# A change to a kernel

A Trainium2 kernel in Tile. Each change is traced through the code before it is run; then its result is given, and at the end why.

## The inputs

From the reference program:

~~~python
D_MODEL = 2048
BATCH = 1
SEQ = 256
DEPTH = 1
GRID_W = 64
CTX_LEN = 256
D_MIX = D_MODEL
D_RWKV = D_MIX // 2
RWKV_HEAD = 64
N_RWKV_HEADS = D_RWKV // RWKV_HEAD
DECAY_LORA = 64
AAA_LORA = 64
GATE_LORA = 160
D_S5 = D_MIX - D_RWKV
S5_GROUP = 16
N_S5_GROUPS = D_S5 // S5_GROUP
S5_STATE = 64
D_FF = 5632
N_MOD = 6
RMS_EPS = 1e-6
LNX_EPS = 64e-5
RWKV_SIZES = (D_RWKV, D_RWKV, D_RWKV, GATE_LORA, DECAY_LORA, DECAY_LORA, AAA_LORA, AAA_LORA)
RWKV_IN = 3 * D_RWKV + GATE_LORA + 2 * DECAY_LORA + 2 * AAA_LORA
N_IN = RWKV_IN + D_S5
kernel_name = "hybrid_rwkv7_s5_prefix_dit_block"
_first_inputs = setup_inputs
_narrow_inputs = setup_inputs
~~~

The reference program's inputs, by name, type and shape:

~~~text
x: float32 [1, 256, 2048]
c: float32 [1, 2048]
ctx: float32 [1, 256, 2048]
c_ctx: float32 [2048]
mod_w: float32 [1, 2048, 12288]
mod_b: float32 [1, 12288]
norm_mix_g: float32 [1, 2048]
w_in: float32 [1, 2048, 4512]
shift_mu: float32 [1, 2, 3488]
rwkv_w0: float32 [1, 2, 1024]
rwkv_w_up: float32 [1, 2, 64, 1024]
rwkv_a0: float32 [1, 2, 1024]
rwkv_a_up: float32 [1, 2, 64, 1024]
rwkv_g_up: float32 [1, 160, 1024]
rwkv_k_k: float32 [1, 1024]
rwkv_k_a: float32 [1, 1024]
rwkv_r_k: float32 [1, 16, 64]
lnx_w: float32 [1, 1024]
lnx_b: float32 [1, 1024]
s5_a_re: float32 [1, 2, 64, 64]
s5_a_im: float32 [1, 2, 64, 64]
s5_log_step: float32 [1, 2, 64]
s5_b_re: float32 [1, 2, 64, 64, 16]
s5_b_im: float32 [1, 2, 64, 64, 16]
s5_c_re: float32 [1, 2, 64, 16, 64]
s5_c_im: float32 [1, 2, 64, 16, 64]
s5_d: float32 [1, 1024]
s5_glu_w: float32 [1, 1024, 1024]
s5_glu_b: float32 [1, 1024]
w_out: float32 [1, 2048, 2048]
norm_ffn_g: float32 [1, 2048]
ffn_w_up: float32 [1, 2048, 11264]
ffn_conv_w: float32 [1, 3, 5632]
ffn_conv_b: float32 [1, 5632]
ffn_w_down: float32 [1, 5632, 2048]
final_norm_g: float32 [2048]
~~~

## The kernel

This version passes the check below. Parts that the changes do not touch are left out, as marked.

~~~python
from contextlib import ExitStack, contextmanager
import numpy as np
import concourse.bacc as _bacc
import concourse.bass as bass
import concourse.tile as tile
from concourse import mybir
from concourse.bass_utils import run_bass_kernel_spmd
F32 = mybir.dt.float32
F32R = mybir.dt.float32r
I32 = mybir.dt.int32
AF = mybir.ActivationFunctionType
ALU = mybir.AluOpType
PSUM = bass.MemoryType.PSUM
D, T, H, FF = 2048, 512, 16, 5632
NP, NF = 8, 44
LN_DECAY = -float(np.exp(-0.5))
# ... lines 17 to 29 left out
CON = {"ident": (0, 128), "blk": (128, 128), "strict": (256, 64), "incl": (320, 64),
# ... lines 31 to 122 left out
class Body:
    def __init__(self, ctx, tc, A, out, dbg=None):
# ... lines 125 to 128 left out
        self.const = ctx.enter_context(tc.tile_pool(name="const", bufs=1))
# ... lines 130 to 133 left out
    def c(self, name):
        o, w = CON[name]
        return self.con[:, o:o + w]
# ... lines 137 to 140 left out
        pool = self.tc.tile_pool(name="ps" + "".join(banks), bufs=2, space=PSUM, side=side)
# ... lines 142 to 148 left out
    def bank(self, tag, dt=F32):
# ... lines 150 to 163 left out
    def weights(self, src, nk, w=128):
# ... lines 165 to 169 left out
        nc.scalar.activation(out=hi, in_=raw, func=AF.Copy)
        nc.vector.tensor_tensor(out=lo, in0=raw, in1=hi.bitcast(F32), op=ALU.subtract)
        return hi, lo
    def split(self, src, hi, lo):
        nc = self.nc
        nc.scalar.activation(out=hi, in_=src, func=AF.Copy)
        nc.vector.tensor_tensor(out=lo, in0=src, in1=hi.bitcast(F32), op=ALU.subtract)
    def product(self, out, parts, nk):
        n = 0
        for k in range(nk):
            whi, wlo, xhi, xlo = parts(k)
            for a, b in ((whi, xhi), (whi, xlo), (wlo, xhi)):
                mm = self.nc.tensor.matmul(out, lhsT=a, rhs=b, start=(n == 0), stop=(n == 3 * nk - 1))
                if n == 0:
                    self.behind(mm)
                n += 1
        return mm.ins.name
    def start(self, hp, first, parts, more):
# ... lines 188 to 199 left out
        nc.scalar.activation(out=th, in_=ccf, func=AF.Tanh, scale=0.5)
# ... lines 201 to 208 left out
        self.kah = self.const.tile([128, 8], F32, name="kah")
        nc.vector.tensor_scalar(out=self.kah, in0=self.v("ka"), scalar1=0.5, scalar2=None, op0=ALU.mult)
        self.kac = self.const.tile([128, 8], F32, name="kac")
        nc.vector.tensor_scalar(out=self.kac, in0=self.v("ka"), scalar1=-0.5, scalar2=1.0, op0=ALU.mult, op1=ALU.add)
# ... lines 213 to 220 left out
        with tc.tile_pool(name="tokp", bufs=1, side="left") as tp, tc.tile_pool(name="modp", bufs=3, side="left") as mp:
# ... lines 222 to 228 left out
            for b in range(5):
# ... lines 230 to 234 left out
                for i, nq in parts:
                    if nq == b:
# ... lines 237 to 240 left out
                        nc.scalar.activation(out=t, in_=job["ps"], func=AF.Copy)
# ... lines 242 to 244 left out
    def modulate(self, tok, b, mp):
# ... lines 246 to 251 left out
        for j in range(4):
# ... lines 253 to 255 left out
            for i, lo, hi in ((1, 0, 256), (0, 256, 512)):
                nc.scalar.activation(out=tok[:, k, lo:hi], in_=tok[:, k, lo:hi], func=AF.Identity,
                                     scale=g1[:, j, i:i + 1], bias=self.mod[:, k, i:i + 1])
            nc.vector.tensor_copy(out=self.hhi[:, k], in_=tok[:, k])
            nc.vector.tensor_tensor(out=self.hlo[:, k], in0=tok[:, k], in1=self.hhi[:, k].bitcast(F32),
                                    op=ALU.subtract)
# ... lines 262 to 274 left out
    def inverse_rms_steps(self, acc, nt, nfeat, eps):
        nc = self.nc
        nb = nt // 128
        ps = self.bank("m")
# ... lines 279 to 286 left out
        for j in range(nb):
            dg = self.sm.tile([128, 128], F32, tag="diag", name="diag")
            nc.vector.tensor_scalar(out=dg, in0=self.c("ident"), scalar1=y[:, j:j + 1], scalar2=None, op0=ALU.mult)
# ... lines 290 to 293 left out
    def mod_steps(self, src, chunk, mp, tag, n=4, tag2="m", bufs=3, wtag="modw"):
        nc = self.nc
        ps = self.bank(tag)
# ... lines 297 to 308 left out
        row = self.sm.tile([128, 512], F32, tag="modrow", name="modrow", bufs=1)
        nc.scalar.activation(out=row, in_=ps, func=AF.Copy)
        pt = self.bank(tag2)
        for j in range(4):
            nc.tensor.matmul(pt[:, 2 * j:2 * j + 2], lhsT=row[:, 128 * j:128 * j + 128], rhs=self.c("msel"),
                             start=True, stop=True)
        nc.vector.tensor_tensor(out=self.mod[:, chunk:chunk + 4],
                                in0=pt[:, 0:8].rearrange("p (k i) -> p k i", i=2),
# ... lines 317 to 332 left out
    def behind(self, mm):
        if self.pace is not None:
            self.tc.add_manual_dep(mm.ins, self.pace, mybir.DependencyInfo(mybir.DependencyClass.NoSync,
# ... lines 336 to 349 left out
    def shift(self, ps, i, q, lo=0, rows=128):
        nc = self.nc
        n = T - lo
        nc.scalar.activation(out=q, in_=ps[0:rows, 0:n], func=AF.Identity, scale=self.mu0[0:rows, i:i + 1])
        o = VEC["mu"][0] + 2 * i
        for side in range(2):
            s = self.vec[0:rows, o + side:o + side + 1]
            a, b = (slice(1, None), slice(0, -1)) if side == 0 else (slice(0, -1), slice(1, None))
# ... lines 358 to 379 left out
        self.nc.vector.tensor_tensor(out=part, in0=part, in1=job["ps"], op=ALU.add)
        return part
    def projected(self, p, j, ps=None):
# ... lines 383 to 387 left out
        q = self.rp.tile([128, T - lo], F32, tag="kvr"[j], name="kvr"[j], bufs=2)
# ... lines 389 to 391 left out
        ps = yield from self.win_steps(27 + jj)
        self.s5_inputs(jj, ps, pool)
    def gates(self):
# ... lines 395 to 397 left out
        for i, s, rows, mi in ((2, self.sgd, 128, 2), (None, self.sgd2, 32, 27)):
            ps = yield from self.win_steps(i, 256, rows)
            self.shift(ps, mi, s, 256, rows)
            nc.scalar.activation(out=s, in_=s, func=AF.Tanh, scale=0.5)
            nc.vector.tensor_scalar(out=s, in0=s, scalar1=0.5, scalar2=0.5, op0=ALU.mult, op1=ALU.add)
            yield
    def broadcast_heads(self, ps, rn, nb):
        with self.apart():
            for j in range(nb):
                for h in range(2):
                    self.nc.tensor.matmul(ps[64 * h:64 * h + 64, 128 * j:128 * j + 128],
                                          lhsT=rn[:, 2 * j + h:2 * j + h + 1].to_broadcast([128, 64]),
                                          rhs=self.c("ident"), start=True, stop=True)
    def head_sums(self, x, nb, scale, eps, clamp=None, tag="m"):
        nc = self.nc
        ps = self.bank(tag)
        with self.apart():
            for j in range(nb):
                nc.tensor.matmul(ps[:, 2 * j:2 * j + 2], lhsT=x[:, 128 * j:128 * j + 128], rhs=self.c("hsel"),
                                 start=True, stop=True)
        ss = self.sm.tile([128, 2 * nb], F32, tag="hs" + tag, name="hs")
        if clamp is not None:
            nc.vector.tensor_scalar(out=ss, in0=ps[:, 0:2 * nb], scalar1=clamp, scalar2=None, op0=ALU.max)
        else:
            nc.vector.tensor_scalar(out=ss, in0=ps[:, 0:2 * nb], scalar1=scale, scalar2=eps, op0=ALU.mult, op1=ALU.add)
        return self.rsqrt(ss, [128, 2 * nb], tag=tag)
    @staticmethod
    def own(t, s):
        w = OWN[s]["w"]
        return (t[:, 0:1280] if s == 0 else t[:, 1280:3328]).rearrange("p (c n) -> p c n", n=w), OWN[s]
    def rev(self, ap, d):
        v = ap.rearrange("p (s t) -> p s t", s=2)
        return v[:, :, ::-1] if d else v
    def prep(self, p):
        nc, rp = self.nc, self.rp
        while (p, 2) not in self.q:
            yield
        k, v, r = (self.q[p, j] for j in range(3))
        lup = rp.tile([128, 2, 128], F32, tag="lup", name="lup", bufs=1)
        nc.sync.dma_start(out=lup, in_=self.A["lup"][:, p, 0:2])
        P = self.pair[p] = {"p": p, "k": k, "v": v, "r": r, "lup": lup, "dir": []}
        sq = rp.tile([128, T], F32, tag="bt", name="sq", bufs=1)
        nc.scalar.activation(out=sq, in_=k, func=AF.Square, scale=self.v("kk", p))
        yield
        rn = self.head_sums(sq, 4, None, None, clamp=1e-24, tag="l")
        yield
        ps = self.bank("l")
        self.broadcast_heads(ps, rn, 4)
        kk = P["kk"] = rp.tile([128, T], F32, tag="kkn", name="kkn", bufs=1)
        nc.vector.scalar_tensor_tensor(out=kk, in0=k, scalar=self.v("kk", p), in1=ps, op0=ALU.mult, op1=ALU.mult)
        yield
        rk = rp.tile([128, 256], F32, tag="rk", name="rk", bufs=1)
        nc.vector.scalar_tensor_tensor(out=rk, in0=r, scalar=self.v("rk", p), in1=k[:, 256:512],
                                       op0=ALU.mult, op1=ALU.mult)
        ps = self.bank("l")
        nc.tensor.matmul(ps[:, 0:256], lhsT=self.c("blk"), rhs=rk, start=True, stop=True)
        bon = rp.tile([128, 256], F32, tag="rk", name="bon", bufs=1)
        nc.vector.tensor_tensor(out=bon, in0=v[:, 256:512], in1=ps[:, 0:256], op=ALU.mult)
        P["bon"] = self.tc.dram_tile([128, 256], F32, name="bon%d" % p)
        nc.sync.dma_start(out=P["bon"], in_=bon)
        yield
    def factors(self, p, d):
        nc, rp, P = self.nc, self.rp, self.pair[p]
        k, r, kk, lup = P["k"], P["r"], P["kk"], P["lup"]
        rows = slice(64 * d, 64 * d + 64)
        seg = "p (s t) -> p s t"
        ch = "p (c t) -> p c t"
        ps = self.bank("l")
        nc.tensor.matmul(ps, lhsT=lup[rows, 0], rhs=self.twd[rows], start=True, stop=True)
        sg = rp.tile([128, T], F32, tag="sg", name="sg", bufs=1)
        nc.scalar.activation(out=sg.rearrange(seg, s=2), in_=self.rev(ps, d), func=AF.Tanh, scale=0.5,
                             bias=self.w0h[:, 8 * d + p:8 * d + p + 1])
        yield
        ps = self.bank("l")
        nc.tensor.matmul(ps, lhsT=lup[rows, 1], rhs=self.ad[rows], start=True, stop=True)
        ta = rp.tile([128, T], F32, tag="ta", name="ta", bufs=1)
        nc.scalar.activation(out=ta.rearrange(seg, s=2), in_=self.rev(ps, d), func=AF.Tanh, scale=0.5,
                             bias=self.a0h[:, 8 * d + p:8 * d + p + 1])
        yield
        nc.vector.tensor_scalar(out=sg, in0=sg, scalar1=0.5, scalar2=0.5, op0=ALU.mult, op1=ALU.add)
        cs = rp.tile([128, T], F32, tag="cs", name="cs", bufs=1)
        for s in range(2):
# ... lines 480 to 487 stand in the diff
        nc.scalar.activation(out=cs, in_=cs, func=AF.Exp, scale=-LN_DECAY)
        dinv = cs
        yield
        kkv = self.rev(kk, d)
# ... lines 492 to 499 stand in the diff
        for s in range(2):
            X, o = self.own(t, s)
            for h, hr in (("E", slice(0, 64)), ("O", slice(64, 128))):
                nc.vector.tensor_tensor(out=X[hr, :, o[h]:o[h] + 64],
                                        in0=sg[hr, 256 * s:256 * s + 256].rearrange(ch, t=64),
                                        in1=kkv[hr, s].rearrange(ch, t=64), op=ALU.mult)
        rv = r[:, ::-1] if d else r
# ... lines 507 to 518 stand in the diff
        nc, rp, P = self.nc, self.rp, self.pair[p]
        v = P["v"]
        t, BK = P["dir"][d]
        i = 2 * (p % 2) + d
        if i == 0:
            self.AD = self.rs.tile([128, 32, 32], F32, tag="AD", name="AD", bufs=1)
            self.L21 = self.rs.tile([128, 32, 32], F32, tag="L21", name="L21", bufs=2)
        seg = "p (s t) -> p s t"
        ch = "p (c t) -> p c t"
        if d:
            vr = rp.tile([128, T], F32, tag="vr", name="vr", bufs=1)
            nc.scalar.activation(out=vr.rearrange(seg, s=2), in_=self.rev(v, 1), func=AF.Copy)
            v = vr
        ps = self.bank("m").rearrange("p (c v) -> p c v", v=64)
        with self.apart():
            for c in range(8):
                for h in range(2):
                    a, b = (0, 64) if h == 0 else (64, 0)
                    nc.tensor.matmul(ps[b:b + 64, c], lhsT=v[a:a + 64, 64 * c:64 * c + 64],
                                     rhs=self.c("ident")[a:a + 64, a:a + 64], start=True, stop=True)
        for s in range(2):
            X, o = self.own(t, s)
            nc.scalar.activation(out=X[:, :, o["V"]:o["V"] + 64], in_=ps[:, 4 * s:4 * s + 4], func=AF.Copy)
        yield
        u0 = 8 * i
        strict = self.c("strict").unsqueeze(1).to_broadcast([128, 4, 64])
        incl = self.c("incl").unsqueeze(1).to_broadcast([128, 4, 64])
        for s in range(2):
            X, o = self.own(t, s)
            pss = [self.bank("g") for h in range(2)]
            with self.apart():
                for c in range(4):
                    w = 64 if s == 0 else 128
# ... lines 552 to 558 stand in the diff
            for h in range(2):
                q0 = 64 * h
                other = slice(64 - q0, 128 - q0)
                x0 = o["EO"[h]]
                pv = pss[h].rearrange("p (c n) -> p c n", n=128)
                la, lr = (0, 64) if (s == 0 or h == 0) else (64, 0)
                u = u0 + 4 * s
                for b in range(2):
                    qr = slice(q0 + 32 * b, q0 + 32 * b + 32)
                    nc.scalar.activation(out=self.AD[qr, :, u:u + 4].rearrange("p t u -> p u t"),
                                         in_=pv[qr, :, la + 32 * b:la + 32 * b + 32], func=AF.Copy)
                qr = slice(q0, q0 + 32)
                nc.scalar.activation(out=self.L21[qr, u:u + 4], in_=pv[qr, :, la + 32:la + 64], func=AF.Copy)
                nc.vector.tensor_tensor(out=X[other, :, x0:x0 + 64], in0=pv[other, :, la:la + 64],
                                        in1=strict[other], op=ALU.mult)
                if s == 1:
                    g0 = o["G"] + 64 * h
                    nc.vector.tensor_tensor(out=X[:, :, g0:g0 + 64], in0=pv[:, :, lr:lr + 64], in1=incl, op=ALU.mult)
                yield
# ... lines 578 to 588 stand in the diff
            self.od_[key] = self.tc.dram_tile([8, 128, (1280, 2048)[s]], F32, name="own%d%d" % key)
        return self.od_[key]
    def solve(self, bt, AD, L21):
        nc, rp = self.nc, self.rs
        AU = rp.tile([128, 32, 32], F32, tag="AU", name="AU", bufs=1)
        flat = "p a b -> p (a b)"
        nc.vector.transpose(out=AU.rearrange(flat), in_=AD.rearrange(flat))
        TM = rp.tile([128, 32, 32], F32, tag="TM", name="TM", bufs=1)
        yield
        nc.gpsimd.memset(TM, 0.0)
        nc.gpsimd.memset(TM.rearrange(flat)[:, 0::33], 1.0)
        tmp = rp.tile([128, 256], F32, tag="tmp", name="tmp", bufs=1)
        for s in range(31):
            n, m = 31 - s, s + 1
            tv = tmp[:, 0:n * m].rearrange("p (a b) -> p a b", b=m)
            nc.gpsimd.tensor_tensor(out=tv, in0=AU[:, s + 1:32, s:s + 1].to_broadcast([128, n, m]),
# ... lines 605 to 618 stand in the diff
        for g in range(2):
            ps = self.bank("m").rearrange("p (u j) -> p u j", j=32)
            with self.apart():
                for u in range(16):
                    for q in (0, 64):
                        nc.tensor.matmul(ps[q + 32:q + 64, u], lhsT=L21[q:q + 32, 16 * g + u],
                                         rhs=D1[q:q + 32, :, 16 * g + u], start=True, stop=True,
                                         tile_position=(q, q + 32))
            yield
            for q in (32, 96):
                nc.scalar.activation(out=FN[q:q + 32, 16 * g:16 * g + 16], in_=ps[q:q + 32], func=AF.Copy, scale=-1.0)
        for g in range(2):
            ps = self.bank("m").rearrange("p (u j) -> p u j", j=32)
            with self.apart():
# ... lines 633 to 646 stand in the diff
        solving = iter(())
        ready, n = None, 0
        for p in range(NP):
            for d in range(2):
                stage = chained(([self.prep(p)] if d == 0 else []) + [self.factors_of(p, d)])
                both = woven(stage, self.products(*ready), 7 + 4 * (d == 0), 9) if ready else stage
                for _ in both:
                    n += 1
                    if n % 2:
                        next(solving, None)
                    yield
                if ready and ready[1] == 1:
                    self.done = p
                    if p % 2 == 0:
                        run(solving)
                        solving = self.solve(p // 2 - 1, self.AD, self.L21)
                        next(solving)
                ready = (p, d)
        yield from self.products(*ready)
        self.done = NP
        run(solving)
        self.solving = self.solve(NP // 2 - 1, self.AD, self.L21)
    def factors_of(self, p, d):
        yield from self.factors(p, d)
    def chain(self, bt):
        nc, rp, tc = self.nc, self.rl, self.tc
# ... lines 673 to 679 stand in the diff
            t = rp.tile([128, 2048], F32, tag="own" + x, name="own", bufs=2)[:, 0:4 * w]
            t = t.rearrange("p (i n) -> p i n", i=4)
            d = self.owned(4 * g, s)[4 * h:4 * h + 4, :, w * c:w * c + w]
            nc.sync.dma_start(out=t, in_=d.rearrange("i p n -> p i n"))
            return t, OWN[s]
        def states(X, o):
            z = []
            for tag, vr in (("ZE", slice(64, 128)), ("ZO", slice(0, 64))):
                t = rp.tile([128, 4, 64], F32, tag=tag + x, name=tag, bufs=2)
                nc.scalar.activation(out=t[vr], in_=X[vr, :, o["V"]:o["V"] + 64], func=AF.Copy)
                z.append(t)
            return z
        own = load(0)
        S, Y = None, None
        ZE, ZO = states(*own)
        nc.vector.memset(ZE[0:64], 0.0)
        nc.vector.memset(ZO[64:128], 0.0)
        for n in range(8):
            X, o = own
            if n < 7:
                own = load(n + 1)
            cb = self.bank("c").rearrange("p (s i v) -> p s i v", s=2, i=4)
            W, U, Sp = cb[:, 0], cb[:, 1], cb[:, 0]
            with self.apart():
                for i in range(4):
                    nc.tensor.matmul(W[0:64, i], lhsT=X[:, i, o["E"]:o["E"] + 64], rhs=ZE[:, i], start=True, stop=True)
                    mm = nc.tensor.matmul(W[64:128, i], lhsT=X[:, i, o["O"]:o["O"] + 64], rhs=ZO[:, i],
                                          start=True, stop=True)
            self.last = mm.ins.name
            Ws = rp.tile([128, 4, 64], F32, tag="Ws" + x, name="Ws", bufs=1)
            nc.scalar.activation(out=Ws, in_=W, func=AF.Copy, scale=-1.0)
            yield
            with self.apart():
                for i in range(4):
                    for q in (0, 64):
                        nc.tensor.matmul(U[q:q + 64, i], lhsT=pt[q:q + 64, :, 8 * i + n],
                                         rhs=Ws[q:q + 64, i], start=True, stop=True)
            nc.scalar.activation(out=ZE[0:64], in_=U[0:64], func=AF.Copy)
            nc.vector.tensor_copy(out=ZO[64:128], in_=U[64:128])
            yield
            if n < 7:
                k = o["K"]
                with self.apart():
                    for i in range(4):
                        nc.tensor.matmul(Sp[0:64, i], lhsT=X[:, i, k:k + 64], rhs=ZE[:, i], start=True, stop=True)
                        nc.tensor.matmul(Sp[64:128, i], lhsT=X[:, i, k + 64:k + 128], rhs=ZO[:, i], start=True, stop=True)
                yield
                dcb = self.dc[:, 4 * bt:4 * bt + 4, n:n + 1].to_broadcast([128, 4, 64])
                src = Sp
                if n:
                    src = rp.tile([128, 4, 64], F32, tag="t1" + x, name="t1", bufs=1)
                    nc.vector.tensor_tensor(out=src, in0=S, in1=Sp, op=ALU.add)
                Z1 = states(*own)
                nc.vector.tensor_tensor(out=Z1[0][0:64], in0=src[0:64], in1=dcb[0:64], op=ALU.mult)
                nc.vector.tensor_tensor(out=Z1[1][64:128], in0=src[64:128], in1=dcb[64:128], op=ALU.mult)
                S1 = rp.tile([128, 4, 64], F32, tag="S" + x, name="S", bufs=2)
                (nc.gpsimd if n and g else nc.vector).tensor_tensor(out=S1, in0=src, in1=dcb, op=ALU.mult)
                yield
            if n >= 4:
                c = n - 4
                yp = self.bank("y")[:, 0:256].rearrange("p (i v) -> p i v", v=64)
                r, gg = o["R"], o["G"]
                for first in (True, False):
                    with self.apart():
                        for i in range(0 if first else 1, 1 if first else 4):
                            for q in (0, 64):
                                nc.tensor.matmul(yp[q:q + 64, i], lhsT=S[q:q + 64, i], rhs=X[q:q + 64, i, r:r + 64],
                                                 start=first, stop=False, skip_group_check=True)
                with self.apart():
                    for i in range(4):
                        for q, Z in ((0, ZE), (64, ZO)):
                            nc.tensor.matmul(yp[q:q + 64, i], lhsT=Z[:, i], rhs=X[:, i, gg + q:gg + q + 64],
                                             start=False, stop=(i == 3), skip_group_check=True)
                if c == 0:
                    Y = self.Y[bt] = self.yp.tile([128, 2, 256], F32, tag="Y", name="Y", bufs=2)
                nc_ = 3 - c
                yf = Y[:, :, 64 * c:64 * c + 64]
                yb = Y[:, :, 64 * nc_:64 * nc_ + 64]
                if c < 2:
                    nc.vector.tensor_copy(out=yf, in_=yp[:, 0::2])
# ... lines 760 to 764 left out
            if n < 7:
                ZE, ZO = Z1
                S = S1
    def post(self, bt, out=None):
        nc, rp = self.nc, self.mp
        y = self.Y[bt].rearrange("p i t -> p (i t)")
        x = str(bt % 2)
        bon = rp.tile([128, 512], F32, tag="bo", name="pb", bufs=1)
        lup = rp.tile([128, 2, 128], F32, tag="pl" + x, name="pl", bufs=1)
        nc.sync.dma_start(out=lup, in_=self.A["lup"][:, 2 * bt:2 * bt + 2, 2])
        lup2 = rp.tile([32, 2, 128], F32, tag="pm" + x, name="pl2", bufs=1)
        nc.sync.dma_start(out=lup2, in_=self.A["lup2"][:, 2 * bt:2 * bt + 2])
        for i in range(2):
            nc.sync.dma_start(out=bon[:, 256 * i:256 * i + 256], in_=self.pair[2 * bt + i]["bon"])
        ps = self.bank("m")
        nc.tensor.matmul(ps, lhsT=self.c("blk"), rhs=y, start=True, stop=True)
        o = rp.tile([128, 512], F32, tag="po" + x, name="po", bufs=1)
        nc.vector.scalar_tensor_tensor(out=o, in0=ps, scalar=-1.0 / 64, in1=y, op0=ALU.mult, op1=ALU.add)
        yield
        sq = self.Y[bt].rearrange("p i t -> p (i t)")
# ... lines 785 to 787 left out
        ps = self.bank("m")
        self.broadcast_heads(ps, rn, 4)
        nc.vector.tensor_tensor(out=o, in0=o, in1=ps, op=ALU.mult)
        ps = self.bank("m")
        for i in range(2):
            p = 2 * bt + i
            c = slice(256 * i, 256 * i + 256)
            nc.scalar.activation(out=o[:, c], in_=o[:, c], func=AF.Identity, scale=self.v("lnw", p),
                                 bias=self.v("lnb", p))
# ... lines 797 to 801 left out
        if out is None:
            d = self.od[bt] = self.tc.dram_tile([128, 512], F32, name="od%d" % bt)
            nc.sync.dma_start(out=d, in_=o)
        else:
            b = 2 * (bt % 2)
# ... lines 807 to 809 left out
        more = True
# ... lines 811 to 815 left out
    def chains(self, g):
        self.rl = self.lx.enter_context(self.tc.tile_pool(name="rl%d" % g, bufs=1, side="left"))
        return self.urgent(woven(self.chain(2 * g), self.chain(2 * g + 1), 1, 1), 0)
    def rwkv(self, first, lx, mx, pl):
# ... lines 820 to 833 left out
        for bt in range(2):
            t = ow.tile([128, 2, 256], F32, tag="ol", name="ol")
            self.nc.sync.dma_start(out=t.rearrange("p i t -> p (i t)"), in_=self.od[bt])
            self.split(t, o[0][:, 2 * bt:2 * bt + 2], o[1][:, 2 * bt:2 * bt + 2])
# ... lines 838 to 856 left out
    def beside(self, tiles, prep, mods, switch, rates=(5, 9), every=1):
# ... lines 858 to 890 left out
    def cmul(self, out, a, b, shape, pool, tag):
# ... lines 892 to 896 left out
        M, S_, A_ = ALU.mult, ALU.subtract, ALU.add
# ... lines 898 to 903 left out
    def s5_params(self, pool):
# ... lines 905 to 926 left out
        q, q2, sn, cs = t("s5q"), t("s5q2"), t("s5sn"), t("s5cs")
# ... lines 928 to 936 left out
        series(cs, [1.0 / 479001600, -1.0 / 3628800, 1.0 / 40320, -1.0 / 720, 1.0 / 24, -0.5])
        V.tensor_tensor(out=cs, in0=cs, in1=q2, op=ALU.mult)
        sh, ch = t("s5sh"), t("s5ch")
        V.scalar_tensor_tensor(out=sh, in0=cs, scalar=1.0, in1=sn, op0=ALU.add, op1=ALU.mult)
        V.tensor_scalar(out=sh, in0=sh, scalar1=2.0, scalar2=None, op0=ALU.mult)
        V.tensor_tensor(out=ch, in0=sn, in1=sn, op=ALU.mult)
        V.tensor_scalar(out=ch, in0=ch, scalar1=-2.0, scalar2=1.0, op0=ALU.mult, op1=ALU.add)
        sa, ca1 = t("s5sa"), t("s5ca")
        V.tensor_tensor(out=sa, in0=sh, in1=ch, op=ALU.mult)
# ... lines 946 to 967 left out
        V.tensor_tensor(out=f[:, 1], in0=f[:, 1], in1=u, op=ALU.subtract)
# ... lines 969 to 981 left out
        for k in range(9):
            nc.scalar.activation(out=Le[:, :, k], in_=L[:, k].rearrange("p i (e n) -> p e i n", n=8), func=AF.Copy)
        self.s5d = [tc.dram_tile([128, 2, 640], F32, name="s5Ld"), tc.dram_tile([128, 2048], F32, name="s5bbd"),
                    tc.dram_tile([128, 8, 144], F32, name="s5Led")]
# ... lines 986 to 996 left out
    def s5_toeplitz(self, pool):
        nc, tc, V = self.nc, self.tc, self.nc.vector
        self.td = [tc.dram_tile([128, 8, 128], F32, name="td%d" % e) for e in range(8)]
# ... lines 1000 to 1002 left out
        for e in range(8):
            L, bb = self.s5_group(pool, e)
            kd = tc.dram_tile([128, 240], F32, name="kd%d" % e)
            for h in range(2):
# ... lines 1007 to 1009 left out
                for par in range(2):
                    hr = slice(64 * par, 64 * par + 64)
                    nc.scalar.activation(out=Bd[hr, :, :, par], in_=bb[hr, 4 * h:4 * h + 4], func=AF.Copy)
# ... lines 1013 to 1016 left out
                for i in range(2):
# ... lines 1018 to 1021 left out
                    if i == 0:
                        V.tensor_tensor(out=MC, in0=MC, in1=t, op=ALU.subtract)
                    else:
                        fl = "p n t h -> p (n t h)"
                        V.scalar_tensor_tensor(out=MC.rearrange(fl), in0=MC.rearrange(fl), scalar=-1.0,
                                               in1=t.rearrange(fl), op0=ALU.mult, op1=ALU.subtract)
# ... lines 1028 to 1039 left out
                nc.scalar.activation(out=ks, in_=ps[0:64, 0:240], func=AF.Copy)
# ... lines 1041 to 1053 left out
    def s5_inputs(self, jj, ps, pool):
        nc = self.nc
        if jj not in self.ud:
            self.ud[jj] = self.tc.dram_tile([8, 16, 8, 64], F32, name="ud%d" % jj)
        u = pool.tile([128, T], F32, tag="u", name="u", bufs=1).rearrange("p (s c) -> p s c", s=8)
        nc.scalar.activation(out=u.rearrange("p s c -> p c s"), in_=ps.rearrange("p (c s) -> p c s", s=8), func=AF.Copy)
        nc.sync.dma_start(out=self.ud[jj].rearrange("s h g c -> (h g) s c"), in_=u)
        ul = pool.tile([128, 256], F32, tag="ul", name="ul", bufs=1)
        nc.scalar.activation(out=ul, in_=ps[:, 256:512], func=AF.Copy, scale=self.v("s5d", jj))
# ... lines 1063 to 1085 left out
    def s5_powers(self, pool, L8):
# ... lines 1087 to 1089 left out
        t = pool.tile([128, 2, 2, 32], F32, name="pt", bufs=1)
        M, S_, A_ = ALU.mult, ALU.subtract, ALU.add
# ... lines 1092 to 1107 left out
    def s5_contexts(self, pool, half):
        V = self.nc.vector
        gs = slice(16 * half, 16 * half + 16)
# ... lines 1111 to 1125 left out
    def s5_increments(self, pool, half):
        nc, V = self.nc, self.nc.vector
        sh = [128, 4, 8, 16]
        for e in range(4 * half, 4 * half + 4):
            L, bb = self.s5_group(pool, e)
            for d in range(2):
                MP = pool.tile([128, 1024], F32, tag="MP", name="MP")
                MP = MP.rearrange("p (n i s h) -> p n i s h", n=4, i=2, s=8)
                ns = slice(d, 8, 2)
# ... lines 1135 to 1140 left out
                for i, op in ((0, ALU.subtract), (1, ALU.add)):
# ... lines 1142 to 1147 left out
                for i in range(2):
                    pt = self.bank("s").rearrange("p (g n) -> p g n", n=128)
                    with self.apart():
                        for g in range(4):
                            nc.tensor.transpose(pt[:, g], MP[:, g, i].rearrange("p s h -> p (s h)"), self.c("ident"))
                    nc.scalar.activation(out=MB[:, :, i], in_=pt, func=AF.Copy)
# ... lines 1154 to 1163 left out
                gs = slice(4 * e, 4 * e + 4)
                for a, o in (((0, 64), 1),) if d == 0 else (((0, 32), 97), ((32, 64), 65)):
                    nc.scalar.activation(out=self.Z[:, o:o + a[1] - a[0], :, gs],
                                         in_=ps[:, :, :, a[0]:a[1]].rearrange("p g i c -> p c i g"), func=AF.Copy)
    def s5_scan(self, pool, half):
        V = self.nc.gpsimd
        gs = slice(16 * half, 16 * half + 16)
        Z = self.Z[:, :, :, gs]
        A, I = self.AR[:, 0, :, :, gs], self.AI[:, 0, :, :, gs]
# ... lines 1173 to 1182 left out
    def s5_outputs(self, pool, half):
        nc, tc, V = self.nc, self.tc, self.nc.vector
        self.yt = self.Z[:, 0:32].rearrange("p n i g -> p (n i g)").rearrange("p (b t g) -> p b t g", b=2, g=8)
        later = []
        for e in range(8 * half, 8 * half + 8):
# ... lines 1188 to 1197 left out
            ta = pool.tile(sh, F32, tag="mt", name="mca", bufs=2)
            V.tensor_tensor(out=MC[:, :, 0], in0=Cv[0], in1=Lv[0], op=ALU.mult)
            (nc.gpsimd if half else V).tensor_tensor(out=ta, in0=Cv[1], in1=Lv[1], op=ALU.mult)
            V.tensor_tensor(out=MC[:, :, 0], in0=MC[:, :, 0], in1=ta, op=ALU.subtract)
# ... lines 1202 to 1206 left out
            V.scalar_tensor_tensor(out=MC[:, :, 1].rearrange(fl), in0=MC[:, :, 1].rearrange(fl), scalar=-1.0,
                                   in1=tb.rearrange(fl), op0=ALU.mult, op1=ALU.subtract)
# ... lines 1209 to 1211 left out
            later.append(self.s5_output(e, MC, TZ))
            if len(later) > 1:
                yield from later.pop(0)
        yield from later.pop(0)
    def s5_output(self, e, MC, TZ):
        nc = self.nc
        ps = self.bank("s")
        b, G = e // 8, e % 2
        with self.tc.manual_schedule(engines={mybir.EngineType.PE}):
# ... lines 1221 to 1225 left out
            for d, i in ((0, 0), (0, 1), (1, 0), (1, 1)):
                for q in range(4):
                    gl = q // 2
                    gp = 2 * e + gl
                    pr = slice(64 * (q % 2), 64 * (q % 2) + 64)
                    X = self.Z[pr, 32:64, i, gp] if d == 0 else self.Z[pr, 66:98, i, gp]
# ... lines 1232 to 1234 left out
        nc.scalar.activation(out=self.yt[:, b, :, 2 * (e // 2 % 4) + G], in_=ps[:, 0:128], func=AF.Copy)
    def s5_gelu(self):
        nc, V = self.nc, self.nc.vector
        for b in range(2):
            ul = self.ul[:, 4 * b:4 * b + 4]
            ulv = ul.rearrange("p q (c t) -> p t q c", t=8)
            for t2 in range(2):
                ps = self.bank("s").rearrange("p (t q c) -> p t q c", t=4, q=4)
                for t in range(4):
                    o = 16 * (4 * t2 + t)
                    mm = nc.tensor.transpose(ps[:, t].rearrange("p q c -> p (q c)"),
                                        self.yt[:, b, o:o + 16].rearrange("p h g -> p (h g)"), self.c("ident"))
                if b == t2 == 0:
                    self.gelu = mm.ins.name
# ... lines 1249 to 1252 left out
    def big_weights(self, src, nk, pool, bufs=3, most=8):
# ... lines 1254 to 1264 left out
    def glu(self, z, pool):
# ... lines 1266 to 1269 left out
        for j in range(8):
# ... lines 1271 to 1275 left out
            nc.scalar.activation(out=t, in_=ps, func=AF.Tanh, scale=0.5, bias=self.glubh[:, j:j + 1])
# ... lines 1277 to 1281 left out
    def mixed(self, pool, wp, out, x, k0, o):
        nc = self.nc
        n = o[0].shape[1]
        for j in range(16):
# ... lines 1286 to 1291 left out
            if k0 == 0:
                nc.scalar.activation(out=self.xg[:, j, 0:256], in_=out[:, j], func=AF.Copy, scale=self.g2[:, j:j + 1])
# ... lines 1294 to 1308 left out
    def ffn_input(self, fp, hp, wp):
# ... lines 1310 to 1327 left out
        for k in range(16):
            t = hp.tile([128, 256], F32, tag="msq", name="h2")
            V.tensor_tensor(out=t, in0=self.xg[:, k, 0:256], in1=rb, op=ALU.mult)
            nc.scalar.activation(out=h2hi[:, k], in_=t, func=AF.Identity, bias=self.mod[:, 48 + k, 0:1])
            V.scalar_tensor_tensor(out=h2lo[:, k], in0=t, scalar=self.mod[:, 48 + k, 0:1], in1=h2hi[:, k].bitcast(F32),
                                   op0=ALU.add, op1=ALU.subtract)
        self.first = []
        for s, ps in enumerate(first):
# ... lines 1336 to 1338 left out
            nc.scalar.activation(out=t, in_=ps[:, 0:256], func=AF.Copy)
            V.tensor_tensor(out=t, in0=t, in1=rb, op=ALU.mult)
            nc.scalar.activation(out=t, in_=t, func=AF.Identity, bias=c)
            self.first.append(t)
    def ffn(self, fp, wp, mods):
# ... lines 1344 to 1347 left out
        row = "p (r t) -> p r t"
        for j in range(NF):
# ... lines 1350 to 1362 left out
            nc.scalar.activation(out=g, in_=pp[0], func=AF.Identity, scale=self.vec[:, cw + NF + j:cw + NF + j + 1],
                                 bias=self.v("cb", j))
# ... lines 1365 to 1373 left out
        for j in range(16):
# ... lines 1375 to 1381 left out
            nc.scalar.activation(out=x[:, j], in_=x[:, j], func=AF.Copy, scale=self.v("gfin", j))
# ... lines 1383 to 1389 left out
def body(tc, A, out):
    with ExitStack() as ctx:
# ... lines 1392 to 1395 left out
        b.uld = tc.dram_tile([8, 128, 256], F32, name="uld")
        left, right = (lambda st, name, bufs=1: st.enter_context(tc.tile_pool(name=name, bufs=bufs, side="left")),
                       lambda st, name, bufs=1: st.enter_context(tc.tile_pool(name=name, bufs=bufs, side="right")))
        hx, lx, mx, sx, sb, p0, pl, pr, pm, wx, ex = (ExitStack() for _ in range(11))
# ... lines 1400 to 1409 left out
        b.rp = left(lx, "rp")
# ... lines 1411 to 1417 left out
        tiles = []
# ... lines 1419 to 1426 left out
        def switch(mods):
# ... lines 1428 to 1431 left out
            pm.enter_context(b.psum("left", m=1))
# ... lines 1433 to 1450 left out
        with tc.tile_pool(name="om", bufs=2, side="right") as om:
            b.ffn_scales(om)
            run(b.mixed(om, fw, b.x, b.x1, 0, b.os))
            for st in (lx, mx, pl, pm, pr):
# ... lines 1455 to 1471 left out
~~~

## The check

Each version is built for the chip and then run in the instruction-level simulator with its race detector on. The run must end, and the outputs must be finite and agree with the reference within bounds. A version can fail by a data race, a semaphore race, a deadlock, NaN or inf, wrong values, a read of memory that it has not written, or a refusal by the build. The simulator fills memory that was never written with NaN and refuses most reads of bytes that still belong to an earlier tile. Tile gives a tile its slot at its first write; tiles of one tag take their slots in the order in which the code first writes them, while other ready work may be reordered; a deadlock over slots is found when the kernel is built.

## Change 1, to the kernel above

~~~diff
--- before.py
+++ after.py
@@ -480,8 +480,9 @@
             nc.vector.tensor_tensor_scan(out=cs[:, 256 * s:256 * s + 256], data0=self.c("smask"),
                                          data1=sg[:, 256 * s:256 * s + 256], initial=0.0, op0=ALU.mult, op1=ALU.add)
         yield
-        nc.vector.tensor_tensor(out=sg, in0=cs, in1=sg, op=ALU.subtract)
-        nc.scalar.activation(out=sg, in_=sg, func=AF.Exp, scale=LN_DECAY)
+        sgc, csc = sg.rearrange(ch, t=64), cs.rearrange(ch, t=64)
+        nc.scalar.activation(out=sgc[:, :, 1:64], in_=csc[:, :, 0:63], func=AF.Exp, scale=LN_DECAY)
+        nc.gpsimd.memset(sgc[:, :, 0:1], 1.0)
         di = rp.tile([128, 256], F32, tag="rk", name="di", bufs=1)
         nc.scalar.activation(out=di, in_=cs[:, 256:512], func=AF.Exp, scale=LN_DECAY)
         nc.scalar.activation(out=self.dc[:, 2 * p + d], in_=cs.rearrange(ch, t=64)[:, :, 63], func=AF.Exp, scale=LN_DECAY)
@@ -492,8 +493,7 @@
         bt = rp.tile([128, T], F32, tag="bt", name="bt", bufs=1)
         nc.vector.scalar_tensor_tensor(out=bt.rearrange(seg, s=2), in0=ta.rearrange(seg, s=2), scalar=1.0, in1=kkv,
                                        op0=ALU.add, op1=ALU.mult)
-        nc.vector.tensor_scalar(out=ta, in0=ta, scalar1=self.kah[:, p:p + 1], scalar2=self.kac[:, p:p + 1],
-                                op0=ALU.mult, op1=ALU.add)
+        nc.scalar.activation(out=ta, in_=ta, func=AF.Identity, scale=self.kah[:, p:p + 1], bias=self.kac[:, p:p + 1])
         nc.vector.tensor_tensor(out=ta.rearrange(seg, s=2), in0=ta.rearrange(seg, s=2), in1=self.rev(k, d), op=ALU.mult)
         yield
         t = rp.tile([128, 3328], F32, tag="own", name="own", bufs=2)
@@ -507,12 +507,14 @@
         nc.vector.tensor_tensor(out=X[:, :, o["R"]:o["R"] + 64], in0=di.rearrange(ch, t=64),
                                 in1=rv.rearrange(ch, t=64), op=ALU.mult)
         yield
-        BK = rp.tile([128, 8, 128], F32, tag="BK", name="BK", bufs=2)
-        for hr, b0 in ((slice(0, 64), 0), (slice(64, 128), 64)):
-            nc.vector.scalar_tensor_tensor(out=BK[hr, :, b0:b0 + 64], in0=bt[hr].rearrange(ch, t=64), scalar=0.5,
-                                           in1=dinv[hr].rearrange(ch, t=64), op0=ALU.mult, op1=ALU.mult)
-            nc.vector.tensor_tensor(out=BK[hr, :, 64 - b0:128 - b0], in0=ta[hr].rearrange(ch, t=64),
-                                    in1=dinv[hr].rearrange(ch, t=64), op=ALU.mult)
+        BK = rp.tile([128, 1088], F32, tag="BK", name="BK", bufs=2)
+        bks = BK[:, 0:1024].rearrange("p (c n) -> p c n", n=128)
+        nc.vector.scalar_tensor_tensor(out=bks[:, :, 0:64], in0=bt.rearrange(ch, t=64), scalar=0.5,
+                                       in1=dinv.rearrange(ch, t=64), op0=ALU.mult, op1=ALU.mult)
+        nc.vector.tensor_tensor(out=bks[:, :, 64:128], in0=ta.rearrange(ch, t=64), in1=dinv.rearrange(ch, t=64),
+                                op=ALU.mult)
+        later = BK[64:128, 64:1088].rearrange("p (c n) -> p c n", n=128)[:, :, 64:128]
+        nc.scalar.activation(out=later[:, ::-1], in_=bks[64:128, ::-1, 0:64], func=AF.Copy)
         P["dir"].append((t, BK))
         yield
     def products(self, p, d):
@@ -552,7 +554,7 @@
                     for h in range(2):
                         hr = slice(64 * h, 64 * h + 64)
                         x1 = o["EO"[h]] if s == 0 else 64 * h
-                        mm = nc.tensor.matmul(pss[h][:, 128 * c:128 * c + w], lhsT=BK[hr, 4 * s + c],
+                        mm = nc.tensor.matmul(pss[h][:, 128 * c:128 * c + w], lhsT=self.pair_of(BK, h, 4 * s + c),
                                               rhs=X[hr, c, x1:x1 + w], start=True, stop=True)
                         self.last = mm.ins.name
             yield
@@ -578,11 +580,17 @@
             ps = self.bank("m").rearrange("p (c v) -> p c v", v=128)
             with self.apart():
                 for c in range(4):
-                    nc.tensor.transpose(ps[:, c], BK[:, 4 * s + c], self.c("ident"))
+                    for h in range(2):
+                        hr = slice(64 * h, 64 * h + 64)
+                        nc.tensor.matmul(ps[:, c, 64 * h:64 * h + 64], lhsT=self.pair_of(BK, h, 4 * s + c),
+                                         rhs=self.c("ident")[hr, hr], start=True, stop=True)
             nc.scalar.activation(out=X[:, :, o["K"]:o["K"] + 128], in_=ps, func=AF.Copy)
             a, b = ((0, 1280), (1280, 3328))[s]
             nc.sync.dma_start(out=self.owned(p, s)[2 * (p % 4) + d], in_=t[:, a:b])
             yield
+    @staticmethod
+    def pair_of(BK, h, c):
+        return BK[64 * h:64 * h + 64, 128 * c + 64 * h:128 * c + 64 * h + 128]
     def owned(self, p, s):
         key = (p // 4, s)
         if key not in self.od_:
@@ -605,14 +613,10 @@
                                     in1=TM[:, s:s + 1, 0:m].to_broadcast([128, n, m]), op=ALU.mult)
             nc.gpsimd.tensor_tensor(out=TM[:, s + 1:32, 0:m], in0=TM[:, s + 1:32, 0:m], in1=tv, op=ALU.subtract)
             yield
-        PT = rp.tile([128, 64, 32], F32, tag="PT", name="PT", bufs=1)
-        for q in range(4):
-            qr = slice(32 * q, 32 * q + 32)
-            b = 32 * (q % 2)
-            nc.vector.transpose(out=PT[qr, b:b + 32].rearrange(flat), in_=TM[qr].rearrange(flat))
-            if q % 2:
-                nc.gpsimd.memset(PT[qr, 0:32], 0.0)
-            yield
+        PT = rp.tile([128, 32, 32], F32, tag="PT", name="PT", bufs=1)
+        nc.vector.transpose(out=PT.rearrange(flat), in_=TM.rearrange(flat))
+        yield
+        M21 = rp.tile([128, 32, 32], F32, tag="M21", name="M21", bufs=1)
         D1 = AU
         nc.vector.transpose(out=D1.rearrange(flat), in_=TM.rearrange("p t s -> p s t"))
         FN = rp.tile([128, 32, 32], F32, tag="TM", name="FN", bufs=1)
@@ -633,14 +637,17 @@
                 for u in range(16):
                     for q in (32, 96):
                         nc.tensor.matmul(ps[q - 32:q, u], lhsT=FN[q:q + 32, 16 * g + u],
-                                         rhs=PT[q:q + 32, 32:64, 16 * g + u], start=True, stop=True,
+                                         rhs=PT[q:q + 32, :, 16 * g + u], start=True, stop=True,
                                          tile_position=(q, q - 32))
             yield
             for q in (0, 64):
-                nc.scalar.activation(out=PT[q:q + 32, 32:64, 16 * g:16 * g + 16].rearrange("p t u -> p u t"),
+                nc.scalar.activation(out=M21[q:q + 32, :, 16 * g:16 * g + 16].rearrange("p t u -> p u t"),
                                      in_=ps[q:q + 32], func=AF.Copy)
-        d = self.pt[bt] = self.tc.dram_tile([128, 2048], F32, name="pt%d" % bt)
-        nc.sync.dma_start(out=d, in_=PT.rearrange(flat))
+        d = self.pt[bt] = [self.tc.dram_tile([128, 1024], F32, name="pt%d" % bt),
+                           self.tc.dram_tile([64, 1024], F32, name="pm%d" % bt)]
+        nc.sync.dma_start(out=d[0], in_=PT.rearrange(flat))
+        for q in (0, 64):
+            nc.sync.dma_start(out=d[1][q // 2:q // 2 + 32], in_=M21[q:q + 32].rearrange(flat))
     def prepare(self):
         self.dc = self.res.tile([128, 16, 8], F32, name="dc")
         self.pair, self.od_, self.pt = {}, {}, {}
@@ -673,7 +680,14 @@
         g, h = bt // 2, bt % 2
         x = str(h)
         pt = rp.tile([128, 64, 32], F32, tag="PT" + x, name="PT", bufs=1)
-        nc.sync.dma_start(out=pt.rearrange("p a b -> p (a b)"), in_=self.pt[bt])
+        for q in range(4):
+            qr, b = slice(32 * q, 32 * q + 32), 32 * (q % 2)
+            nc.sync.dma_start(out=pt[qr, b:b + 32].rearrange("p a b -> p (a b)"), in_=self.pt[bt][0][qr])
+            if q % 2:
+                nc.gpsimd.memset(pt[qr, 0:32], 0.0)
+            else:
+                nc.sync.dma_start(out=pt[qr, 32:64].rearrange("p a b -> p (a b)"),
+                                  in_=self.pt[bt][1][16 * q:16 * q + 32])
         def load(n):
             s, c = n // 4, n % 4
             w = OWN[s]["w"]
~~~

### Trace

1. Hunks in order.
- H1 (`factors`): `sg = exp(LN_DECAY*(cs-sg))` becomes a ScalarE Exp of `cs` shifted one column per 64-chunk, plus a GpSimd memset of column 0 to 1.0.
- H2: the `ta` affine moves to ScalarE Identity, scale `kah`, bias `kac`.
- H3: `BK` becomes [128,1088], tag BK, bufs 2; two full-height VectorE writes and a reversed ScalarE copy inside the tile.
- H4: the lhsT in `products` becomes `pair_of(BK,h,4s+c)`.
- H5: the transpose into bank "m" becomes two K=64 matmuls per c; `pair_of` is added.
- H6: `PT` shrinks to [128,32,32]; new tag `M21` in `rs`.
- H7: the second solve loop writes `M21`; DRAM tiles `pt%d`, `pm%d`.
- H8: `chain` assembles `pt` from six DMAs and two memsets.

2. H1. Is the shifted cs equal to cs-sg? The scan computes state = smask*state + sg. The contents of `smask` are left out. The printed use `cs...[:, :, 63]` as `dc` fits a reset every 64 columns. Then cs[t]-sg[t] = cs[t-1] for t>0 and 0 at t=0, where exp gives 1.0. The Exp writes columns 1..63, the memset column 0, so `sg` is fully covered. Both overwrite what the scan read; these are tracked tile accesses. The in-place `out=cs, in_=cs` Exp follows the new read in program order on the same tile. GpSimd touches SBUF only. Values agree up to rounding.

3. H2. Identity gives ta*kah+kac with fp32 [128,1] pointers, the same formula. The earlier `bt` read of `ta` on VectorE is a tracked write-after-read. Equal.

4. H3, layout. Old: partitions 0:64 hold [b|a] per chunk, partitions 64:128 hold [a|b]. New `bks`: all partitions hold b at 128c..128c+64, a at 128c+64..128c+128. `later` chunk c covers columns 64+128c+64..64+128c+128 = 128(c+1)..128(c+1)+64; for c=7 that is 1024..1088, inside the tile. The copy moves b_c to the slot of b_{c+1} on partitions 64:128. `pair_of(BK,1,c)` reads 128c+64..128c+192 = [a_c | moved b_c], and `pair_of(BK,0,c)` reads [b_c|a_c]. Both match the old layout if the copy is right. Columns 1024:1088 of partitions 0:64 are never written; h=0 reaches column 1024 at most, exclusive, so they are never read.

5. H3, overlap. Does the copy destroy its own source? The chunks run reversed: read 896..960, write 1024..1088; read 768..832, write 896..960; last, read 0..64, write 128..192. Each written range was read one chunk earlier in the same stream, so an ordered stream reads before it overwrites. The skill's overlap warning concerns VectorE 2-port modes; for ScalarE the Trainium skill does not say. The reversal `[:, ::-1]` is what makes the order safe, and negative free steps already occur in `self.rev`. Input and output both start at partition 64. Closed on element order, with a small remainder for a builder overlap check.

6. H4. lhsT partitions `hr` match `X[hr]`, K=64, M=128. Banks `pss[h]` differ per row tile as before. Nothing changes here but the address.

7. H5, values. The old transpose gave ps[n,c,p] = BK_old[p,c,n]. New: out[n, 64h+j] = sum_k pair[k,n]*ident[hr,hr][k,j] = BK_old[64h+j,c,n]. Same values, fp32 operands, each matmul with start=True on its own columns, nothing accumulates.

8. H5, banks. Can two row tiles collide? Trip c=0: h=0 has lhsT and rhs at partitions 0:64 (row tile 0), output `ps[:, 0, 0:64]`, partitions 0..127. h=1 has operands at 64:128 (row tile 64), output `ps[:, 0, 64:128]`, partitions 0..127, in the same bank "m". Trips c=1..3 repeat this at columns 128c and 128c+64, up to 448:512. So consecutive matmuls from different row tiles write all four quadrants of one bank. The Trainium skill, "PSUM — Partial Sum Buffer", states that different row tiles cannot access one bank at the same time, that software must synchronise them, and that such writes of one tiling mode into one bank × quadrant raise the collision error at four or more columns; these have 64. The Trainium skill, "TensorE: Matmul & The Clock Gate", states that matmuls in distinct row groups run concurrently, a few ns apart. Tile gives two TensorE instructions queue order only, which does not cover row tiles.

9. Does `with self.apart():` close step 8? Its body is left out. The printed uses show how the passing code arranges row tiles. The V transpose sends row tile 0 to `ps[64:128]` and row tile 64 to `ps[0:64]`: different quadrants. The solve loops use `tile_position=(q, q+32)` and `(q, q-32)`: different quadrants. `U[q:q+64]` and `yp[q:q+64]` follow their row tile. The one printed place with K=64 and M=128 is H4's matmul, and it allocates `pss = [self.bank("g") for h in range(2)]`, a bank per row tile, although it also sits inside `apart`. H5 has that same K=64, M=128 shape with one bank and no printed wait between h=0 and h=1. The conflict stands on the printed lines.

10. H6/H7. One transpose over 128 partitions works in 32×32 blocks per quadrant, like the existing `AU` transpose, so new PT[qr,:] equals old PT[qr,b:b+32]. For q=32,96 old b=32, so `PT[q:q+32,:,u]` equals old `[32:64]`. `M21` is written on partitions 0:32 and 64:96 for g=0,1 (u 0..31), and only those are stored: rows 0:32 and 32:64 of d[1]. Space in `rs`: PT 8 KiB becomes 4 + 4 KiB; in `self.rp`, BK grows 256 bytes twice. `FN` shares tag TM and is written after both transposes read `TM`. Whether `pm%d` clashes with another DRAM name cannot be seen; the printed "pm"+x is an SBUF tag.

11. H8. q=0: [0:32] from PT, [32:64] from d[1][0:32]. q=1: [32:64] from PT, [0:32] zero. q=2: d[1][16*2:64] = rows 32:64, written by q=64. q=3 like q=1. All of `pt` is written before `lhsT=pt[q:q+64,:,8i+n]`, and the writes are disjoint. Correct.

12. Weighing. Steps 2–7, 10 and 11 keep values and coverage. The overlapping ScalarE copy of step 5 is a possible issue, closed by the reversed order. Step 8 is met at the end of the first `products(0,0)`, s=0, c=0, on every schedule, since the two matmuls are adjacent and independent. The forecast is a PSUM bank conflict between row tiles; the unseen `apart` leaves room for a pass, and a build-time refusal of the same conflict is the second possibility.

Verdict before the run: it fails with a data race (chance of passing: 36 in 100).

### Result

The version failed with a data race.

~~~text
PsumBankConflict: PSUM bank conflict (core 0): PE WRITE(ps_m_1873) and the earlier PE WRITE(ps_m_1873) both use PSUM bank 2, partitions 0-31, and nothing orders them: the earlier instruction is PE instruction #656 and engine PE is only synchronized with PE instructions through #644. PSUM collision: two Tensor Engine matmuls from different row tiles (stationary operands at SBUF partitions 0 and 64, tiling mode 64x128) write the same PSUM bank quadrant (partitions 0-127 and 0-127) without ordering. The PE array runs different row tiles of one tiling mode concurrently; on trn2 this is NRT error 1004 (PSUM_COLLISION) at 4 or more fp32 columns per matmul and silently wrong sums at 1-2 columns.
Prior Instruction I-1874 :  PE Matmult out=[dt.float32@ps_m_1873_set:[[512, 128], [1, 64]]] in=[dt.float32@con_64_set:[[772, 64], [1, 64]], dt.float32@BK_1734_set:[[1088, 64], [1, 128]]] start_tensor_calc=True stop_tensor_calc=True tile_size=(64, 128) tile_position=(0, 0) 
Current Instruction I-1875 :  PE Matmult out=[dt.float32@ps_m_1873_set+64:[[512, 128], [1, 64]]] in=[dt.float32@con_64_set+49472:[[772, 64], [1, 64]], dt.float32@BK_1734_set+69696:[[1088, 64], [1, 128]]] start_tensor_calc=True stop_tensor_calc=True tile_size=(64, 128) tile_position=(64, 0) 
~~~

## Trying a fix

Steps 8 and 9 found it: I-1874 and I-1875 are trip c=0 with h=0 and h=1, row tiles 0 and 64, both in `ps_m_1873`, bank 2. Each row tile needs its own bank; tag "g" already supplies two at once for `pss`.

~~~diff
--- before.py
+++ after.py
@@ -578,12 +578,14 @@
                     nc.vector.tensor_tensor(out=X[:, :, g0:g0 + 64], in0=pv[:, :, lr:lr + 64], in1=incl, op=ALU.mult)
                 yield
-            ps = self.bank("m").rearrange("p (c v) -> p c v", v=128)
+            pks = [self.bank("g")[:, 0:256].rearrange("p (c v) -> p c v", v=64) for h in range(2)]
             with self.apart():
                 for c in range(4):
                     for h in range(2):
                         hr = slice(64 * h, 64 * h + 64)
-                        nc.tensor.matmul(ps[:, c, 64 * h:64 * h + 64], lhsT=self.pair_of(BK, h, 4 * s + c),
+                        nc.tensor.matmul(pks[h][:, c], lhsT=self.pair_of(BK, h, 4 * s + c),
                                          rhs=self.c("ident")[hr, hr], start=True, stop=True)
-            nc.scalar.activation(out=X[:, :, o["K"]:o["K"] + 128], in_=ps, func=AF.Copy)
+            for h in range(2):
+                k0 = o["K"] + 64 * h
+                nc.scalar.activation(out=X[:, :, k0:k0 + 64], in_=pks[h], func=AF.Copy)
             a, b = ((0, 1280), (1280, 3328))[s]
             nc.sync.dma_start(out=self.owned(p, s)[2 * (p % 4) + d], in_=t[:, a:b])
~~~

Row tiles 0 and 64 now write different live tiles, hence different banks, and the two copies fill the same 128 K columns. Tag "g" already holds two tiles at once, and the `pss` reads precede the new writes, so no slot deadlock is expected and no bank is added. What remains is the overlapping ScalarE copy, the smaller `PT`, or the reassembly in `chain`, whose later uses the first run never reached. Chance of passing: 82 in 100.

The patched version passed the check.

The run confirms that a bank per half removes the conflict and that values agree; the two matmuls are still not ordered against each other, and need not be, as they no longer share a bank; the patched version was not run on a chip. The patch cures the fault and keeps every hunk, none proven alone. "Each row tile needs its own bank" is too strong: an ordering would also do, and so would full-height contractions, `BK[:, 128c+64h:128c+64h+128]` against columns 64h to 64h+64 of `ident`, once columns 1024:1088 of partitions 0:64 are written. One copy becomes two, and these halves now compete with `pss` for tag "g". No other printed place shows the slip.

## Why change 1 failed

The Trainium skill, "PSUM — Partial Sum Buffer", decides it: writes from different row tiles of one tiling mode to one bank × quadrant must be ordered by software, and at 64 columns a chip raises PSUM_COLLISION, so the harm is real. Before the change, one full-height `nc.tensor.transpose` per chunk contracted over all 128 partitions, so there was one row tile.

The trace in hindsight. Step 8 decided it. Step 12 places it "at the end of the first `products(0,0)`", which is too late: s=1 follows. Step 9 is false in "The one printed place with K=64 and M=128 is H4's matmul": `factors` has two more, `lhsT=lup[rows, 0]` and `lhsT=lup[rows, 1]`, both on the row tile of d and each behind its own `self.bank("l")` call. Step 9 rested on the left-out `apart`; the message shows it does not order the pair, and the build did not refuse. Step 2 guessed the left-out `smask`, and step 5 left a remainder for the overlapping ScalarE copy; the patched version keeps both and agrees in the simulator.

To carry over. When a full-height transpose or matmul is split into K=64 halves at SBUF partitions 0 and 64, list each half's output bank and partitions. Halves that share a bank × quadrant need a cure such as separate banks, different quadrants, an ordering, or a full-height contraction with every byte of the wider operand written.
